# A change to a kernel

A Trainium2 kernel in Tile. Each change is traced through the code before it is run; then its result is given, and at the end why.

## The inputs

From the reference program:

~~~python
D_MODEL = 1024
BATCH = 1
SEQ = 1024
DEPTH = 2
CHUNK = 64
SB_HEADS = 8
SB_HEAD_DIM = D_MODEL // 16
SB_WIDTH = SB_HEADS * SB_HEAD_DIM
SB_BLOCK = 128
HG_HEAD_DIM = D_MODEL // 8
HG_HEADS = 4
HG_WIDTH = HG_HEADS * HG_HEAD_DIM
HG_CHUNK = CHUNK // 4
MIX_WIDTH = SB_WIDTH + HG_WIDTH
IN_WIDTH = 3 * SB_WIDTH + 4 * HG_WIDTH
SPLIT_POINTS = (SB_WIDTH, 2 * SB_WIDTH, 3 * SB_WIDTH,
                3 * SB_WIDTH + HG_WIDTH, 3 * SB_WIDTH + 2 * HG_WIDTH,
                3 * SB_WIDTH + 3 * HG_WIDTH)
CONV_WIDTH = 31
D_FF = 4 * D_MODEL
N_AB = (DEPTH + 1) // 2
N_CONV = DEPTH // 2
RMS_EPS = 1e-6
LN_EPS = 1e-5
kernel_name = "hybrid_stickbreak_hgrn2_conformer_trunk"
_first_inputs = setup_inputs
_narrow_inputs = setup_inputs
~~~

The reference program's inputs, by name, type and shape:

~~~text
x: float32 [1, 1024, 1024]
norm_mix_g: float32 [2, 1024]
norm_ffn_g: float32 [2, 1024]
w_in_ab: float32 [1, 1024, 3584]
w_out_ab: float32 [1, 1024, 1024]
hg_lb_logits: float32 [3, 512]
hg_norm_g: float32 [1, 4, 128]
conv_w_glu: float32 [1, 1024, 2048]
conv_b_glu: float32 [1, 2048]
conv_w_dw: float32 [1, 31, 1024]
conv_b_dw: float32 [1, 1024]
conv_ln_g: float32 [1, 1024]
conv_ln_b: float32 [1, 1024]
conv_w_pw: float32 [1, 1024, 1024]
conv_b_pw: float32 [1, 1024]
w_ff1: float32 [2, 1024, 4096]
w_ff2: float32 [2, 4096, 1024]
final_norm_g: float32 [1024]
~~~

## The kernel

This version passes the check below. Parts that the changes do not touch are left out, as marked.

~~~python
from contextlib import ExitStack
import concourse.bass as bass
import concourse.tile as tile
from concourse import mybir
from concourse.masks import make_identity
from concourse._compat import with_exitstack
F32 = mybir.dt.float32
F32R = mybir.dt.float32r
BF16 = mybir.dt.bfloat16
AF = mybir.ActivationFunctionType
ALU = mybir.AluOpType
PSUM = bass.MemoryType.PSUM
P = 128
D = 1024
T = 1024
H = 512
KT = D // P
# ... lines 18 to 24 stand in the diff
V_BGLU, V_DW, V_BDW, V_LNG, V_LNB, V_BPW, V_FIN = 48, 64, 312, 320, 328, 336, 344
NV = 352
@with_exitstack
def kernel_body(
    ctx: ExitStack,
    tc: tile.TileContext,
    xT: bass.AP,
    vecs: bass.AP,
    w_in: bass.AP,
    w_out: bass.AP,
    w_glu: bass.AP,
    w_pw: bass.AP,
    w_ff1: bass.AP,
    w_ff2: bass.AP,
    out: bass.AP,
):
    nc = tc.nc
    PE, ACT, DVE, POOL = nc.tensor, nc.scalar, nc.vector, nc.gpsimd
    const = ctx.enter_context(tc.tile_pool(name="const", bufs=1))
    wp = ctx.enter_context(tc.tile_pool(name="wp", bufs=3))
    up = ctx.enter_context(tc.tile_pool(name="up", bufs=16))
    hx = ctx.enter_context(tc.tile_pool(name="hx", bufs=2 * KT))
    tp = ctx.enter_context(tc.tile_pool(name="tp", bufs=2))
    pm = ctx.enter_context(tc.tile_pool(name="pm", bufs=2, space=PSUM))
    vec = const.tile([P, NV], F32, name="vec")
    nc.scalar.dma_start(vec, vecs)
    ident = const.tile([P, P], F32, name="ident")
    make_identity(nc, ident)
    ones = const.tile([P, P], F32, name="ones")
    DVE.memset(ones, 1.0)
    nhalf = const.tile([P, 4], F32, name="nhalf")
    POOL.memset(nhalf, -0.5)
    o_dram = [tc.dram_tile([P, T], F32, name=f"o_dram{i}") for i in range(KT)]
    def panel(src, n):
        raw = wp.tile([P, KT * P], F32, tag="wraw", name="wraw", bufs=2)
        nc.sync.dma_start(raw[:, :n], src)
        hl = wp.tile([P, 2, KT * P], F32R, tag="whl", name="whl")
        with tc.high_priority(offset=PRIO):
            ACT.activation(hl[:, 0, :n], raw[:, :n], AF.Copy)
            DVE.tensor_tensor(hl[:, 1, :n], raw[:, :n], hl[:, 0, :n].bitcast(F32), ALU.subtract)
        return hl
    def gemm(ps, hl, mov, koff=0, start=True, stop=True):
        n = len(mov)
        for k in range(n):
            c = slice((k + koff) * P, (k + koff + 1) * P)
            hi, lo = mov[k]
            PE.matmul(ps, hl[:, 0, c], hi, start=start and k == 0, stop=False)
            PE.matmul(ps, hl[:, 0, c], lo, start=False, stop=False)
            PE.matmul(ps, hl[:, 1, c], hi, start=False, stop=stop and k == n - 1)
    def stats(pool, tag, src, count, eps, dst):
        ps = pool.tile([P, H], F32, tag=tag, name="st")
        for c in range(4):
            PE.matmul(ps[:, 2 * c:2 * c + 2], src[:, c * P:(c + 1) * P], ones[:, 0:2],
                      start=True, stop=True, skip_group_check=True)
        m = tp.tile([P, 4], F32, tag="st_m", name="st_m")
        DVE.tensor_scalar(m, ps[:, 0:8:2], 1.0 / count, eps, ALU.mult, ALU.add)
        r = tp.tile([P, 4], F32, tag="st_r", name="st_r")
        POOL.tensor_tensor(r, m, nhalf, ALU.pow)
        t = tp.tile([P, 4], F32, tag="st_t", name="st_t")
        DVE.tensor_tensor(t, r, r, ALU.mult)
        DVE.tensor_tensor(t, t, m, ALU.mult)
        DVE.tensor_scalar(t, t, -0.5, 1.5, ALU.mult, ALU.add)
        DVE.tensor_tensor(r, r, t, ALU.mult)
        pb = pool.tile([P, H], F32, tag=tag, name="stb")
        for c in range(4):
            dg = tp.tile([P, P], F32, tag="st_dg", name="st_dg")
            DVE.tensor_scalar(dg, ident, r[:, c:c + 1], None, ALU.mult)
            PE.matmul(pb[:, c * P:(c + 1) * P], ones, dg, start=True, stop=True, skip_group_check=True)
        ACT.activation(dst, pb, AF.Copy)
    def colsum_sq(src, each=None):
        acc = tp.tile([P, H], F32, tag="acc", name="acc", bufs=1)
        for k in range(KT):
            x = src(k)
            if each is not None:
                each(k, x)
            if k == 0:
                ACT.activation(acc, x, AF.Square)
            else:
                sq = tp.tile([P, H], F32, tag="sq", name="sq")
                ACT.activation(sq, x, AF.Square)
                DVE.tensor_tensor(acc, acc, sq, ALU.add)
        return acc
    def split(t, x):
        ACT.activation(t[:, 0], x, AF.Copy)
        DVE.tensor_tensor(t[:, 1], x, t[:, 0].bitcast(F32), ALU.subtract)
    def utile(name):
        return up.tile([P, 2, H], F32R, tag="u", name=name)
    def parts(ts):
        return [(t[:, 0], t[:, 1]) for t in ts]
    def htile(name):
        return hx.tile([P, H], F32, tag="hx", name=name)
    def scaled(src, gcol, r):
        us = []
        for k in range(KT):
            t = tp.tile([P, H], F32, tag="sq", name="un")
            DVE.scalar_tensor_tensor(t, src(k), vec[:, gcol + k:gcol + k + 1], r, ALU.mult, ALU.mult)
            us.append(utile("u"))
            split(us[k], t)
        return parts(us)
# ... lines 124 to 137 stand in the diff
    mx = wk.tile([P, 4], F32, name="lbmx")
    ex = wk.tile([P, 3, 4], F32, name="lbex")
    DVE.tensor_tensor(mx, lg[:, 0], lg[:, 1], ALU.max)
    DVE.tensor_tensor(mx, mx, lg[:, 2], ALU.max)
    for r in range(3):
        DVE.tensor_tensor(ex[:, r], lg[:, r], mx, ALU.subtract)
    ACT.activation(ex, ex, AF.Exp)
    DVE.tensor_tensor(mx, ex[:, 0], ex[:, 1], ALU.add)
    DVE.tensor_tensor(mx, mx, ex[:, 2], ALU.add)
    DVE.reciprocal(mx, mx)
    DVE.tensor_tensor(lb, ex[:, 0], mx, ALU.mult)
    DVE.tensor_scalar(lbc, lb, -1.0, 1.0, ALU.mult, ALU.add)
    identb = wk.tile([P, P], BF16, name="identb")
    DVE.tensor_copy(identb, ident)
    negm = wk.tile([P, P], BF16, name="negm")
    POOL.memset(negm, 0.0)
    POOL.affine_select(negm, negm, pattern=[[-1, P]], compare_op=ALU.is_gt, fill=-1e30,
                       base=0, channel_multiplier=1)
    cmask = wk.tile([P, P], F32, name="cmask")
    POOL.memset(cmask, 1.0)
    POOL.affine_select(cmask, cmask, pattern=[[1, P]], compare_op=ALU.is_ge, fill=0.0,
                       base=0, channel_multiplier=-1)
    cm = cmask.rearrange("p (b s) -> p b s", s=32)
# ... lines 161 to 323 stand in the diff
                ACT.activation(sT[b:b + s, :, b + s:b + 2 * s], z[b:b + s, :, b + s:b + 2 * s], AF.Copy)
# ... lines 325 to 364 stand in the diff
    def o_out(k, hf):
        def put(t):
            nc.scalar.dma_start(o_dram[k][:, hf * H:(hf + 1) * H], t)
        return put
    def load_o(hf, ks):
        us = {}
        for k in ks:
            raw = wp.tile([P, KT * P], F32, tag="wraw", name="oraw", bufs=2)
            nc.scalar.dma_start(raw[:, :H], o_dram[k][:, hf * H:(hf + 1) * H])
            us[k] = utile("ou")
            split(us[k], raw[:, :H])
        return us
    def project(w, u, hf, bias=None):
        for n in range(KT):
            hl = panel(w[n], D)
            ps = pm.tile([P, H], F32, tag="mm", name="mm")
            gemm(ps, hl, u)
            d = hs(hf)(n)
            with tc.high_priority(offset=PRIO):
                if bias is None:
                    DVE.tensor_tensor(d, d, ps, ALU.add)
                else:
                    DVE.scalar_tensor_tensor(d, ps, vec[:, bias + n:bias + n + 1], d, ALU.add, ALU.add)
    def load_x(hf):
# ... lines 389 to 431 stand in the diff
    cv = ctx.enter_context(tc.tile_pool(name="cv", bufs=1))
    pm2 = ctx.enter_context(tc.tile_pool(name="pm2", bufs=1, space=PSUM))
    def mm():
        return pm2.tile([P, H], F32, tag="mm2", name="mm2", bufs=4)
    def rt():
        return tq.tile([P, H], F32, tag="rbc", name="rbc", bufs=2)
    def norm(hf, gcol):
        r = rt()
        stats(pm2, "st", colsum_sq(hs(hf)), D, 1e-6, r)
        return scaled(hs(hf), gcol, r)
    def mlp_norm(layer, hf):
        return norm(hf, V_FFN + 8 * layer)
    def mlp(layer, hf, u):
        for f0 in range(0, FT, GF):
            hid = []
            for f in range(f0, f0 + GF):
                hl = panel(w_ff1[layer, f], D)
                ps = mm()
                gemm(ps, hl, u)
                with tc.high_priority(offset=PRIO):
                    t = tq.tile([P, H], F32, tag="relu", name="relu")
                    ACT.activation(t, ps, AF.Relu)
                    hh = hid_p.tile([P, 2, H], F32R, tag="hid", name="hid")
                    ACT.activation(hh[:, 0], t, AF.Square)
                    s = tq.tile([P, H], F32, tag="sqr", name="sqr")
                    ACT.activation(s, t, AF.Square)
                    DVE.tensor_tensor(hh[:, 1], s, hh[:, 0].bitcast(F32), ALU.subtract)
                hid.append(hh)
                yield
            for n in range(KT):
                hl = panel(w_ff2[layer, n, :, f0 * P:(f0 + GF) * P], GF * P)
                ps = mm()
                gemm(ps, hl, parts(hid))
                d = hs(hf)(n)
                with tc.high_priority(offset=PRIO):
                    DVE.tensor_tensor(d, d, ps, ALU.add)
                yield
    halo = cv.tile([P, KT, HALO], F32, name="halo")
    def glu(hf, u, c):
        hl = panel(w_glu[KT + c], D)
        pg = pm.tile([P, H], F32, tag="mm", name="pg")
        gemm(pg, hl, u)
        hl = panel(w_glu[c], D)
        pa = pm.tile([P, H], F32, tag="mm", name="pa")
        gemm(pa, hl, u)
        a = cv.tile([P, HALO + H], F32, tag="ay", name="a", bufs=9)
        tg = tq.tile([P, H], F32, tag="tg", name="tg", bufs=1)
        with tc.high_priority(offset=PRIO):
            ACT.activation(tg, pg, AF.Sigmoid, bias=vec[:, V_BGLU + KT + c:V_BGLU + KT + c + 1])
            DVE.scalar_tensor_tensor(a[:, HALO:], pa, vec[:, V_BGLU + c:V_BGLU + c + 1], tg, ALU.add, ALU.mult)
            if hf == 0:
                POOL.memset(a[:, :HALO], 0.0)
                POOL.tensor_copy(halo[:, c], a[:, H:H + HALO])
            else:
                POOL.tensor_copy(a[:, :HALO], halo[:, c])
        return a
    def conv(a, c):
        y = cv.tile([P, HALO + H], F32, tag="ay", name="y", bufs=9)
        y = y[:, :H]
        w = lambda j: vec[:, V_DW + c * NTAP + j:V_DW + c * NTAP + j + 1]
        DVE.tensor_scalar(y, a[:, 0:H], w(0), vec[:, V_BDW + c:V_BDW + c + 1], ALU.mult, ALU.add)
        for j in range(1, NTAP):
            DVE.scalar_tensor_tensor(y, a[:, j:j + H], w(j), y, ALU.mult, ALU.add)
        return y
    def ln_silu(ys):
        acc = tp.tile([P, H], F32, tag="acc", name="lacc", bufs=1)
        DVE.tensor_tensor(acc, ys[0], ys[1], ALU.add)
        for c in range(2, KT):
            DVE.tensor_tensor(acc, acc, ys[c], ALU.add)
        ps = pm2.tile([P, H], F32, tag="st", name="mean")
        PE.matmul(ps, ones, acc, start=True, stop=True)
        mu = tp.tile([P, H], F32, tag="sq", name="mu")
        ACT.activation(mu, ps, AF.Copy, scale=1.0 / D)
        for c in range(KT):
            DVE.tensor_tensor(ys[c], ys[c], mu, ALU.subtract)
        r = rt()
        stats(pm2, "st", colsum_sq(lambda c: ys[c]), D, 1e-5, r)
        res = []
        for c in range(KT):
            DVE.tensor_tensor(ys[c], ys[c], r, ALU.mult)
            DVE.tensor_scalar(ys[c], ys[c], vec[:, V_LNG + c:V_LNG + c + 1],
                              vec[:, V_LNB + c:V_LNB + c + 1], ALU.mult, ALU.add)
            sg = tp.tile([P, H], F32, tag="sq", name="sg")
            ACT.activation(sg, ys[c], AF.Sigmoid)
            DVE.tensor_tensor(sg, ys[c], sg, ALU.mult)
            res.append(utile("cu"))
            split(res[c], sg)
        return parts(res)
    def pw(cu, hf):
        project(w_pw, cu, hf, V_BPW)
    def final(hf):
        r = rt()
        src = hs(hf)
        stats(pm2, "st", colsum_sq(src), D, 1e-6, r)
        for k in range(KT):
            o = tq.tile([P, H], F32, tag="sqr", name="fo")
            DVE.scalar_tensor_tensor(o, src(k), vec[:, V_FIN + k:V_FIN + k + 1], r, ALU.mult, ALU.mult)
            nc.scalar.dma_start(out[:, k, hf * H:(hf + 1) * H], o)
    def steps(gen, n=None):
        for _ in range(n if n is not None else 1000):
            if next(gen, gen) is gen:
                break
    def glu_conv(hf, u, gen, skip):
        ys = []
        for c in range(KT):
            a = glu(hf, u, c)
            ys.append(conv(a, c))
            if c >= skip:
                steps(gen, 4)
        steps(gen, 4 * skip)
        return ys
    ua = mlp_norm(0, 0)
    project(w_out, ou[1], 1)
    m = mlp(0, 0, ua)
    steps(m, 16)
    ub = mlp_norm(0, 1)
    steps(m)
    ug = norm(0, V_MIX + 8)
    m = mlp(0, 1, ub)
    steps(m, 8)
    ys = glu_conv(0, ug, m, 0)
    cu = ln_silu(ys)
    steps(m)
    ug = norm(1, V_MIX + 8)
# ... lines 556 to 560 left out
    steps(m, 24)
    pw(cu, 1)
    ub = mlp_norm(1, 1)
    steps(m)
    final(0)
    m = mlp(1, 1, ub)
    steps(m)
# ... lines 568 to 572 left out
def _cols(v):
    import numpy as np
    return np.ascontiguousarray(v.reshape(-1, P).T)
def layout(inputs):
# ... lines 577 to 579 left out
    for hd in range(8):
        qk = [np.arange(64) + 64 * hd, np.arange(64) + 512 + 64 * hd]
        cols += qk if hd % 2 == 0 else qk[::-1]
    cols = np.concatenate(cols + [np.arange(512) + c for c in (1024, 2048, 1536, 2560, 3072)])
    dw = a["conv_w_dw"][0].T.reshape(KT, P, NTAP).transpose(1, 0, 2).reshape(P, KT * NTAP)
# ... lines 585 to 588 left out
    return {
        "xT": np.ascontiguousarray(a["x"][0].T.reshape(KT, P, T).transpose(1, 0, 2)),
        "vecs": np.ascontiguousarray(vecs),
        "w_in": _panels(a["w_in_ab"][0][:, cols]),
        "w_out": _panels(a["w_out_ab"][0]),
# ... lines 594 to 598 left out
def kernel(**inputs):
# ... lines 600 to 606 left out
    args = [nc.dram_tensor(k, v.shape, _mybir.dt.from_np(v.dtype), kind="ExternalInput").ap()
            for k, v in arrays.items()]
    args.append(nc.dram_tensor("outT", (P, KT, T), F32, kind="ExternalOutput").ap())
# ... lines 610 to 613 left out
    return np.ascontiguousarray(got.transpose(2, 1, 0).reshape(1, T, D))
~~~

## The check

Each version is built for the chip and then run in the instruction-level simulator with its race detector on. The run must end, and the outputs must be finite and agree with the reference within bounds. A version can fail by a data race, a semaphore race, a deadlock, NaN or inf, wrong values, a read of memory that it has not written, or a refusal by the build. The simulator fills memory that was never written with NaN and refuses most reads of bytes that still belong to an earlier tile. Tile gives a tile its slot at its first write; tiles of one tag take their slots in the order in which the code first writes them, while other ready work may be reordered; a deadlock over slots is found when the kernel is built.

## Change 1, to the kernel above

~~~diff
--- before.py
+++ after.py
@@ -18,7 +18,6 @@
 FT = 32
 NTAP = 31
 HALO = NTAP - 1
-WT = 1
 GF = 8
 PRIO = 400
 V_MIX, V_FFN, V_LB, V_HGN = 0, 16, 32, 44
@@ -124,14 +123,23 @@
     s1 = ctx.enter_context(ExitStack())
     wk = s1.enter_context(tc.tile_pool(name="wk", bufs=1))
     pz = s1.enter_context(tc.tile_pool(name="pz", bufs=2, space=PSUM))
-    u0 = []
+    xs = [[htile("xk") for _ in range(KT)] for _ in range(2)]
     for hf in range(2):
-        xs = [htile("xk") for _ in range(KT)]
         for k in range(KT):
-            (nc.scalar if k % 2 else nc.sync).dma_start(xs[k], xT[:, k, hf * H:(hf + 1) * H])
-        rm = wk.tile([P, H], F32, tag="ot", name="rm", bufs=2)
-        stats(pz, "tr", colsum_sq(lambda k: xs[k]), D, 1e-6, rm)
-        u0.append(scaled(lambda k: xs[k], V_MIX, rm))
+            nc.sync.dma_start(xs[hf][k], xT[:, k, hf * H:(hf + 1) * H])
+    us = []
+    for k in range(KT):
+        us.append(utile("u"))
+        g = vec[:, V_MIX + k:V_MIX + k + 1]
+        with tc.high_priority(offset=PRIO):
+            ACT.activation(us[k][:, 0], xs[0][k], AF.Copy, scale=g)
+            DVE.scalar_tensor_tensor(us[k][:, 1], xs[0][k], g, us[k][:, 0].bitcast(F32), ALU.mult, ALU.subtract)
+    u0 = [parts(us), None]
+    rm0 = wk.tile([P, H], F32, name="rm0")
+    stats(pz, "tr", colsum_sq(lambda k: xs[0][k]), D, 1e-6, rm0)
+    rm1 = wk.tile([P, H], F32, tag="ot", name="rm1", bufs=2)
+    stats(pz, "tr", colsum_sq(lambda k: xs[1][k]), D, 1e-6, rm1)
+    u0[1] = scaled(lambda k: xs[1][k], V_MIX, rm1)
     lg = vec[:, V_LB:V_LB + 12].rearrange("p (r h) -> p r h", r=3)
     lb = const.tile([P, 4], F32, name="lb")
     lbc = const.tile([P, 4], F32, name="lbc")
@@ -161,163 +169,182 @@
     POOL.affine_select(cm, cm, pattern=[[-32, 4], [0, 32]], compare_op=ALU.is_ge,
                        fill=0.0, base=0, channel_multiplier=1)
     N_QK, N_V, N_F, N_Q, N_I, N_G = 0, 8, 12, 16, 20, 24
+    wl = {}
+    def w_panel(n):
+        if n not in wl:
+            wl[n] = panel(w_in[n], D)
+        return wl[n]
+    def proj(n, hf, copy=False):
+        ps = pm.tile([P, H], F32, tag="mm", name="mm")
+        gemm(ps, w_panel(n), u0[hf])
+        if hf and not copy:
+            return ps
+        raw = wk.tile([P, H], F32, tag="raw", name="raw", bufs=2)
+        with tc.high_priority(offset=PRIO):
+            if hf:
+                ACT.activation(raw, ps, AF.Copy)
+            else:
+                DVE.tensor_tensor(raw, ps, rm0, ALU.mult)
+        return raw
     kl = wk.tile([P, T], F32R, name="kl")
-    vh = {}
-    def v_proj(pr):
-        hl = panel(w_in[N_V + pr], D)
-        for h in range(2):
-            vh[2 * pr + h] = wk.tile([P, KT, P], F32R, tag="vh", name="vh", bufs=3)
-        for hf in range(2):
-            ps = pm.tile([P, H], F32, tag="mm", name="mm")
-            gemm(ps, hl, u0[hf])
-            raw = wk.tile([P, H], F32, tag="raw", name="raw", bufs=2)
-            with tc.high_priority(offset=PRIO):
-                ACT.activation(raw, ps, AF.Copy)
-            pt = pz.tile([P, 4, P], F32, tag="tr", name="vtr")
-            for c in range(4):
-                PE.transpose(pt[:, c], raw[:, c * P:(c + 1) * P], ident)
-            for h in range(2):
-                dst = vh[2 * pr + h][:, 4 * hf:4 * hf + 4]
-                hi, lo = dst[:, :, 64 * h:64 * h + 64], dst[:, :, 64 - 64 * h:128 - 64 * h]
-                src = pt[:, :, 64 * h:64 * h + 64]
-                ACT.activation(hi, src, AF.Copy)
-                DVE.tensor_tensor(lo, src, hi.bitcast(F32), ALU.subtract)
-    def qk_proj(hd):
-        qs = wk.tile([P, T], F32R, tag="qs", name="qs", bufs=2)
-        kd = wk.tile([P, T], F32R, tag="kd", name="kd", bufs=2)
+    qs, kd, vn, vh = {}, {}, {}, {}
+    def v_proj(pr, hf):
+        if hf == 0:
+            vn[pr] = wk.tile([P, KT, P], F32, tag="vn", name="vn")
+        raw = proj(N_V + pr, hf, copy=True)
+        pt = pz.tile([P, 4, P], F32, tag="tr", name="vtr")
+        for c in range(4):
+            PE.transpose(pt[:, c], raw[:, c * P:(c + 1) * P], ident)
+        ACT.activation(vn[pr][:, 4 * hf:4 * hf + 4], pt, AF.Copy)
+    def qk_proj(hd, hf):
+        if hf == 0:
+            kd[hd] = wk.tile([P, T], F32R, tag="kd", name="kd", bufs=2)
+        qs[hd, hf] = wk.tile([P, H], F32R, tag="qs", name="qs", bufs=3)
         a, b = (slice(0, 64), slice(64, 128)) if hd % 2 == 0 else (slice(64, 128), slice(0, 64))
-        hl = panel(w_in[N_QK + hd], D)
-        for hf in range(2):
-            tk = slice(hf * H, (hf + 1) * H)
-            ps = pm.tile([P, H], F32, tag="mm", name="mm")
-            gemm(ps, hl, u0[hf])
-            with tc.high_priority(offset=PRIO):
-                ACT.activation(kd[b, tk], ps[b], AF.Copy)
-                ACT.activation(qs[a, tk], ps[a], AF.Copy)
-                DVE.tensor_tensor(kl[a, tk], ps[b], kd[b, tk].bitcast(F32), ALU.subtract)
-                DVE.tensor_tensor(qs[b, tk], ps[a], qs[a, tk].bitcast(F32), ALU.subtract)
-            nc.gpsimd.dma_start(kd[a, tk], kd[b, tk])
-        return qs, kd
-    def attn(hd, hf, qs, kd):
+        tk = slice(hf * H, (hf + 1) * H)
+        ps = proj(N_QK + hd, hf)
+        with tc.high_priority(offset=PRIO):
+            ACT.activation(kd[hd][b, tk], ps[b], AF.Copy)
+            ACT.activation(qs[hd, hf][a], ps[a], AF.Copy)
+            DVE.tensor_tensor(kl[a, tk], ps[b], kd[hd][b, tk].bitcast(F32), ALU.subtract)
+            DVE.tensor_tensor(qs[hd, hf][b], ps[a], qs[hd, hf][a].bitcast(F32), ALU.subtract)
+        nc.gpsimd.dma_start(kd[hd][a, tk], kd[hd][b, tk])
+    def v_split(hd):
+        h = hd % 2
+        vh[hd] = wk.tile([P, KT, P], F32R, tag="vh", name="vh", bufs=2)
+        hi, lo = vh[hd][:, :, 64 * h:64 * h + 64], vh[hd][:, :, 64 - 64 * h:128 - 64 * h]
+        src = vn[hd // 2][:, :, 64 * h:64 * h + 64]
+        ACT.activation(hi, src, AF.Copy)
+        DVE.tensor_tensor(lo, src, hi.bitcast(F32), ALU.subtract)
+    def attn(hd, hf):
         rows = slice(0, 64) if hd % 2 == 0 else slice(64, 128)
         other = slice(64, 128) if hd % 2 == 0 else slice(0, 64)
-        ot = wk.tile([P, H], F32, tag="ot", name="ot", bufs=2)
-        av = pz.tile([P, H], F32, tag="av", name="av")
+        live = {}
+        def weights(i):
+            nk = (i + 1) * P
+            be = wk.tile([P, T], F32, tag="be", name="be", bufs=3)
+            ke = wk.tile([P, T], F32, tag="ke", name="ke", bufs=2)
+            q = slice((i % 4) * P, (i % 4 + 1) * P)
+            for c0 in range(0, nk, H):
+                w = min(H, nk - c0)
+                z = pz.tile([P, H], F32, tag="z", name="z")
+                PE.matmul(z[:, :w], qs[hd, hf][:, q], kd[hd][:, c0:c0 + w], start=True, stop=False)
+                if c0 + w == nk:
+                    PE.matmul(z[:, w - P:w], identb, negm, start=False, stop=False, skip_group_check=True)
+                PE.matmul(z[:, :w], qs[hd, hf][rows, q], kl[rows, c0:c0 + w], start=False, stop=True)
+                ACT.activation(ke[:, c0:c0 + w], z[:, :w], AF.Sigmoid, scale=-0.125)
+                ACT.activation(be[:, c0:c0 + w], z[:, :w], AF.Sigmoid, scale=0.125)
+            kr = ke[:, 0:nk][:, ::-1]
+            DVE.tensor_tensor_scan(kr, kr, kr, 1.0, ALU.mult, ALU.min)
+            DVE.tensor_tensor(be[:, 0:nk - 1], be[:, 0:nk - 1], ke[:, 1:nk], ALU.mult)
+            live[i] = be
+        def apply(g, nb, b0):
+            qo = g * 256
+            i0 = 4 * hf + 2 * g
+            pt = pz.tile([P, 2, 256], F32, tag="tr", name="wtr")
+            last = b0 == nb - 2
+            for b in range(2):
+                for i in range(2):
+                    if last and b == 1 and i == 0:
+                        continue
+                    PE.transpose(pt[:, b, i * P:(i + 1) * P],
+                                 live[i0 + i][:, (b0 + b) * P:(b0 + b + 1) * P], ident)
+            wt = wk.tile([P, 2, 2, 256], F32R, tag="wt", name="wt", bufs=2)
+            for bs, cs in ([(slice(0, 2), slice(0, 256))] if not last else
+                           [(slice(0, 1), slice(0, 256)), (slice(1, 2), slice(P, 256))]):
+                ACT.activation(wt[:, 0, bs, cs], pt[:, bs, cs], AF.Copy)
+                DVE.tensor_tensor(wt[:, 1, bs, cs], pt[:, bs, cs],
+                                  wt[:, 0, bs, cs].bitcast(F32), ALU.subtract)
+            def mul(b, part, start, stop):
+                o = P if last and b == 1 else 0
+                PE.matmul(live["av"][:, qo + o:qo + 256], vh[hd][:, b0 + b, :], wt[:, part, b, o:],
+                          start=start, stop=stop, skip_group_check=not (start or stop))
+            mul(0, 0, last, False)
+            mul(1, 0, False, False)
+            mul(1, 1, False, False)
+            mul(0, 1, False, b0 == 0)
+        def begin():
+            if hf == 0:
+                v_split(hd)
+            live["av"] = pz.tile([P, H], F32, tag="av", name="av")
+        def end():
+            ot = wk.tile([P, H], F32, tag="ot", name="ot", bufs=2)
+            ACT.activation(ot[rows], live["av"][other], AF.Copy)
+            DVE.tensor_tensor(ot[rows], live["av"][rows], ot[rows], ALU.add)
+            nc.scalar.dma_start(o_dram[hd // 2][rows, hf * H:(hf + 1) * H], ot[rows])
+        steps = [begin]
         for g in range(2):
-            ws = []
-            for i in (4 * hf + 2 * g, 4 * hf + 2 * g + 1):
-                nk = (i + 1) * P
-                be = wk.tile([P, T], F32, tag="be", name="be", bufs=3)
-                ke = wk.tile([P, T], F32, tag="ke", name="ke", bufs=2)
-                q = slice(i * P, (i + 1) * P)
-                for c0 in range(0, nk, H):
-                    w = min(H, nk - c0)
-                    z = pz.tile([P, H], F32, tag="z", name="z")
-                    PE.matmul(z[:, :w], qs[:, q], kd[:, c0:c0 + w], start=True, stop=False)
-                    if c0 + w == nk:
-                        PE.matmul(z[:, w - P:w], identb, negm, start=False, stop=False,
-                                  skip_group_check=True)
-                    PE.matmul(z[:, :w], qs[rows, q], kl[rows, c0:c0 + w], start=False, stop=True)
-                    ACT.activation(ke[:, c0:c0 + w], z[:, :w], AF.Sigmoid, scale=-0.125)
-                    ACT.activation(be[:, c0:c0 + w], z[:, :w], AF.Sigmoid, scale=0.125)
-                kr = ke[:, 0:nk][:, ::-1]
-                DVE.tensor_tensor_scan(kr, kr, kr, 1.0, ALU.mult, ALU.min)
-                DVE.tensor_tensor(be[:, 0:nk - 1], be[:, 0:nk - 1], ke[:, 1:nk], ALU.mult)
-                ws.append(be)
-            nb = 4 * hf + 2 * g + 2
-            qo = g * 256
-            for b0 in range(nb - 2, -1, -2):
-                pt = pz.tile([P, 2, 256], F32, tag="tr", name="wtr")
-                last = b0 == nb - 2
-                for b in range(2):
-                    for i in range(2):
-                        if last and b == 1 and i == 0:
-                            continue
-                        PE.transpose(pt[:, b, i * P:(i + 1) * P],
-                                     ws[i][:, (b0 + b) * P:(b0 + b + 1) * P], ident)
-                wt = wk.tile([P, 2, 2, 256], F32R, tag="wt", name="wt", bufs=WT)
-                for bs, cs in ([(slice(0, 2), slice(0, 256))] if not last else
-                               [(slice(0, 1), slice(0, 256)), (slice(1, 2), slice(P, 256))]):
-                    ACT.activation(wt[:, 0, bs, cs], pt[:, bs, cs], AF.Copy)
-                    DVE.tensor_tensor(wt[:, 1, bs, cs], pt[:, bs, cs],
-                                      wt[:, 0, bs, cs].bitcast(F32), ALU.subtract)
-                def mul(b, part, start, stop):
-                    o = P if last and b == 1 else 0
-                    PE.matmul(av[:, qo + o:qo + 256], vh[hd][:, b0 + b, :], wt[:, part, b, o:],
-                              start=start, stop=stop, skip_group_check=not (start or stop))
-                mul(0, 0, last, False)
-                mul(1, 0, False, False)
-                mul(1, 1, False, False)
-                mul(0, 1, False, b0 == 0)
-        ACT.activation(ot[rows], av[other], AF.Copy)
-        DVE.tensor_tensor(ot[rows], av[rows], ot[rows], ALU.add)
-        nc.scalar.dma_start(o_dram[hd // 2][rows, hf * H:(hf + 1) * H], ot[rows])
+            i0 = 4 * hf + 2 * g
+            steps += [lambda i=i0: weights(i), lambda i=i0 + 1: weights(i)]
+            steps += [lambda g=g, nb=i0 + 2, b0=b0: apply(g, nb, b0) for b0 in range(i0, -1, -2)]
+        return steps + [end]
     two = lambda t: t.rearrange("p (b two) -> p b two", two=2)
     bc = lambda t, n, s: t.unsqueeze(2).broadcast_to([P, n, s])
-    states = {}
-    def hg_proj(hd, hf, what, hl, t):
-        ps = pm.tile([P, H], F32, tag="mm", name="mm")
-        gemm(ps, hl, u0[hf])
+    hin, carry = {}, {}
+    def hg_proj(hd, what, hf):
+        n = {"f": N_F, "q": N_Q, "i": N_I, "g": N_G}[what] + hd
+        src = proj(n, hf, copy=what == "i")
+        t = None if what == "i" else htile("h" + what)
         with tc.high_priority(offset=PRIO):
             if what == "f":
-                t["f"] = ff = htile("hf")
-                t["k"] = kk = htile("hk")
-                ACT.activation(ff, ps, AF.Sigmoid)
-                DVE.tensor_scalar(ff, ff, lbc[:, hd:hd + 1], lb[:, hd:hd + 1], ALU.mult, ALU.add)
-                DVE.tensor_scalar(kk, ff, -1.0, 1.0, ALU.mult, ALU.add)
+                ACT.activation(t, src, AF.Sigmoid)
+                DVE.tensor_scalar(t, t, lbc[:, hd:hd + 1], lb[:, hd:hd + 1], ALU.mult, ALU.add)
             elif what == "q":
-                t["q"] = htile("hq")
-                ACT.activation(t["q"], ps, AF.Copy)
-            elif what == "i":
-                raw = wk.tile([P, H], F32, tag="raw", name="raw", bufs=2)
-                ACT.activation(raw, ps, AF.Copy)
-            else:
-                t["g"] = htile("hg")
-                ACT.activation(t["g"], ps, AF.Sigmoid)
-                DVE.tensor_tensor(t["g"], t["g"], ps, ALU.mult)
+                ACT.activation(t, src, AF.Copy)
+            elif what == "g":
+                ACT.activation(t, src, AF.Sigmoid)
+                DVE.tensor_tensor(t, t, src, ALU.mult)
         if what == "i":
             pt = pz.tile([P, 4, P], F32, tag="tr", name="itr")
             for c in range(4):
-                PE.transpose(pt[:, c], raw[:, c * P:(c + 1) * P], ident)
-            t["i"] = htile("hi").rearrange("p (c v) -> p c v", c=4)
-            ACT.activation(t["i"], pt, AF.Copy)
-    def hg(hd, hf, t, dst):
-        ff, kk, qd, iv = t["f"], t["k"], t["q"], t["i"]
-        pp = htile("hp")
-        b16 = lambda t: t.rearrange("p (b s) -> p b s", s=16)
-        POOL.memset(pp, 0.0)
-        DVE.tensor_copy(b16(pp)[:, :, 0], b16(ff)[:, :, 0])
-        DVE.memset(b16(ff)[:, :, 0], 0.0)
-        DVE.tensor_tensor_scan(pp, ff, pp, 1.0, ALU.mult, ALU.add)
-        tot = wk.tile([P, 32], F32, tag="tot", name="tot")
-        DVE.tensor_copy(tot, b16(pp)[:, :, 15])
-        DVE.tensor_tensor(qd, qd, pp, ALU.mult)
-        DVE.reciprocal(ff, pp)
-        rtot = wk.tile([P, 16], F32, tag="rtot", name="rtot")
-        DVE.tensor_copy(rtot, b16(ff)[:, 0::2, 15])
-        DVE.tensor_tensor(ff, ff, kk, ALU.mult)
-        b32 = lambda t: t.rearrange("p (b two s) -> p b two s", two=2, s=16)
-        DVE.tensor_tensor(b32(qd)[:, :, 0], b32(qd)[:, :, 0], bc(rtot, 16, 16), ALU.mult)
-        DVE.tensor_tensor(b32(ff)[:, :, 0], b32(ff)[:, :, 0], bc(two(tot)[:, :, 0], 16, 16), ALU.mult)
-        tots = [tot]
-        for lv in range(3):
-            n = 16 >> lv
-            x = wk.tile([P, n], F32, tag=f"tot{n}", name="tots")
-            DVE.tensor_tensor(x, two(tots[-1])[:, :, 0], two(tots[-1])[:, :, 1], ALU.mult)
-            tots.append(x)
-        sT = tp.tile([P, H], F32, tag="acc", name="sT", bufs=1).rearrange("p (c q) -> p c q", c=4)
+                PE.transpose(pt[:, c], src[:, c * P:(c + 1) * P], ident)
+            t = htile("hi").rearrange("p (c v) -> p c v", c=4)
+            ACT.activation(t, pt, AF.Copy)
+        hin[hd, what, hf] = t
+    def hg(hd, hf, dst):
+        L = {}
+        def gates():
+            ff, qd = hin[hd, "f", hf], hin[hd, "q", hf]
+            kk, pp = htile("hk"), htile("hp")
+            DVE.tensor_scalar(kk, ff, -1.0, 1.0, ALU.mult, ALU.add)
+            b16 = lambda t: t.rearrange("p (b s) -> p b s", s=16)
+            POOL.memset(pp, 0.0)
+            DVE.tensor_copy(b16(pp)[:, :, 0], b16(ff)[:, :, 0])
+            DVE.memset(b16(ff)[:, :, 0], 0.0)
+            DVE.tensor_tensor_scan(pp, ff, pp, 1.0, ALU.mult, ALU.add)
+            tot = wk.tile([P, 32], F32, tag="tot", name="tot")
+            DVE.tensor_copy(tot, b16(pp)[:, :, 15])
+            DVE.tensor_tensor(qd, qd, pp, ALU.mult)
+            DVE.reciprocal(ff, pp)
+            L["rtot"] = wk.tile([P, 16], F32, tag="rtot", name="rtot")
+            DVE.tensor_copy(L["rtot"], b16(ff)[:, 0::2, 15])
+            DVE.tensor_tensor(ff, ff, kk, ALU.mult)
+            L["tots"] = [tot]
+            for lv in range(3):
+                n = 16 >> lv
+                x = wk.tile([P, n], F32, tag=f"tot{n}", name="tots")
+                DVE.tensor_tensor(x, two(L["tots"][-1])[:, :, 0], two(L["tots"][-1])[:, :, 1], ALU.mult)
+                L["tots"].append(x)
         def scores():
+            ff, qd = hin[hd, "f", hf], hin[hd, "q", hf]
             z = pz.tile([P, 4, P], F32, tag="z", name="zs")
             for c in range(4):
                 cc = slice(c * P, (c + 1) * P)
                 PE.matmul(z[:, c], ff[:, cc], qd[:, cc], start=True, stop=True, skip_group_check=True)
             return z
-        z = scores()
-        DVE.tensor_tensor(sT, z, cmask.unsqueeze(1).broadcast_to([P, 4, P]), ALU.mult)
-        w32 = lambda t: t.rearrange("p (b s) -> p b s", s=32)
-        DVE.tensor_tensor(w32(qd), w32(qd), bc(two(tot)[:, :, 0], 16, 32), ALU.mult)
-        DVE.tensor_tensor(w32(ff), w32(ff), bc(two(tot)[:, :, 1], 16, 32), ALU.mult)
-        for lv in (1, 2):
+        def level0():
+            ff, qd, tot = hin[hd, "f", hf], hin[hd, "q", hf], L["tots"][0]
+            b32 = lambda t: t.rearrange("p (b two s) -> p b two s", two=2, s=16)
+            DVE.tensor_tensor(b32(qd)[:, :, 0], b32(qd)[:, :, 0], bc(L["rtot"], 16, 16), ALU.mult)
+            DVE.tensor_tensor(b32(ff)[:, :, 0], b32(ff)[:, :, 0], bc(two(tot)[:, :, 0], 16, 16), ALU.mult)
+            L["sT"] = tp.tile([P, H], F32, tag="acc", name="sT", bufs=1).rearrange("p (c q) -> p c q", c=4)
+            z = scores()
+            DVE.tensor_tensor(L["sT"], z, cmask.unsqueeze(1).broadcast_to([P, 4, P]), ALU.mult)
+            w32 = lambda t: t.rearrange("p (b s) -> p b s", s=32)
+            DVE.tensor_tensor(w32(qd), w32(qd), bc(two(tot)[:, :, 0], 16, 32), ALU.mult)
+            DVE.tensor_tensor(w32(ff), w32(ff), bc(two(tot)[:, :, 1], 16, 32), ALU.mult)
+        def level(lv):
+            ff, qd, sT = hin[hd, "f", hf], hin[hd, "q", hf], L["sT"]
             s = 16 << lv
             z = scores()
             for b in range(0, P, 2 * s):
@@ -325,40 +352,56 @@
             nb = H // (2 * s)
             qv = qd.rearrange("p (b two s) -> p b two s", two=2, s=s)
             kv = ff.rearrange("p (b two s) -> p b two s", two=2, s=s)
-            tv = two(tots[lv])
+            tv = two(L["tots"][lv])
             DVE.tensor_tensor(qv[:, :, 1], qv[:, :, 1], bc(tv[:, :, 0], nb, s), ALU.mult)
             DVE.tensor_tensor(kv[:, :, 0], kv[:, :, 0], bc(tv[:, :, 1], nb, s), ALU.mult)
-        pt = pz.tile([P, 4, P], F32, tag="tr", name="ktr")
-        for c in range(4):
-            PE.transpose(pt[:, c], ff[:, c * P:(c + 1) * P], ident)
-        kn = wk.tile([P, H], F32, tag="raw", name="kn", bufs=2).rearrange("p (c d) -> p c d", c=4)
-        ACT.activation(kn, pt, AF.Copy)
-        n = 4 if hf == 0 else 3
-        kv = pz.tile([P, 4, P], F32, tag="tr", name="kv")
-        for c in range(n):
-            PE.matmul(kv[:, c], kn[:, c], iv[:, c], start=True, stop=True, skip_group_check=True)
-        before = [states[hd]] if hf else [None]
-        st = wk.tile([P, 4, P], F32, tag="state", name="state", bufs=2)
-        for c in range(n):
-            if before[-1] is None:
-                DVE.tensor_copy(st[:, c], kv[:, c])
-            else:
-                DVE.scalar_tensor_tensor(st[:, c], before[-1], tots[3][:, c:c + 1], kv[:, c], ALU.mult, ALU.add)
-            before.append(st[:, c])
-        states[hd] = st[:, 3]
-        av = pz.tile([P, 4, P], F32, tag="av", name="ho")
-        for c in range(4):
-            PE.matmul(av[:, c], iv[:, c], sT[:, c], start=True, stop=before[c] is None)
-            if before[c] is not None:
-                PE.matmul(av[:, c], before[c], qd[:, c * P:(c + 1) * P], start=False, stop=True)
-        avf = av.rearrange("p c q -> p (c q)")
-        sq = tp.tile([P, H], F32, tag="sq", name="hsq")
-        ACT.activation(sq, avf, AF.Square)
-        rh = wk.tile([P, H], F32, tag="ot", name="hrh", bufs=2)
-        stats(pz, "tr", sq, P, 1e-6, rh)
-        DVE.scalar_tensor_tensor(rh, avf, vec[:, V_HGN + hd:V_HGN + hd + 1], rh, ALU.mult, ALU.mult)
-        DVE.tensor_tensor(rh, rh, t["g"], ALU.mult)
-        dst(rh)
+        def state():
+            ff, iv = hin[hd, "f", hf], hin[hd, "i", hf]
+            pt = pz.tile([P, 4, P], F32, tag="tr", name="ktr")
+            for c in range(4):
+                PE.transpose(pt[:, c], ff[:, c * P:(c + 1) * P], ident)
+            kn = wk.tile([P, H], F32, tag="raw", name="kn", bufs=2).rearrange("p (c d) -> p c d", c=4)
+            ACT.activation(kn, pt, AF.Copy)
+            n = 4 if hf == 0 else 3
+            kv = pz.tile([P, 4, P], F32, tag="tr", name="kv")
+            for c in range(n):
+                PE.matmul(kv[:, c], kn[:, c], iv[:, c], start=True, stop=True, skip_group_check=True)
+            before = [carry.get(hd)]
+            st = tp.tile([P, H], F32, tag="sq", name="state").rearrange("p (c v) -> p c v", c=4)
+            for c in range(n):
+                if c == 3:
+                    carry[hd] = new = wk.tile([P, P], F32, tag="carry", name="carry")
+                else:
+                    new = st[:, c]
+                if before[-1] is None:
+                    DVE.tensor_copy(new, kv[:, c])
+                else:
+                    DVE.scalar_tensor_tensor(new, before[-1], L["tots"][3][:, c:c + 1], kv[:, c],
+                                             ALU.mult, ALU.add)
+                before.append(new)
+            L["before"] = before
+        def output():
+            qd, iv, before = hin[hd, "q", hf], hin[hd, "i", hf], L["before"]
+            av = pz.tile([P, 4, P], F32, tag="av", name="ho")
+            for c in range(4):
+                PE.matmul(av[:, c], iv[:, c], L["sT"][:, c], start=True, stop=before[c] is None)
+                if before[c] is not None:
+                    PE.matmul(av[:, c], before[c], qd[:, c * P:(c + 1) * P], start=False, stop=True)
+            L["av"] = av.rearrange("p c q -> p (c q)")
+            sq = tp.tile([P, H], F32, tag="sq", name="hsq")
+            ACT.activation(sq, L["av"], AF.Square)
+            L["rh"] = wk.tile([P, H], F32, tag="ot", name="hrh", bufs=2)
+            stats(pz, "tr", sq, P, 1e-6, L["rh"])
+        def finish():
+            rh = L["rh"]
+            DVE.scalar_tensor_tensor(rh, L["av"], vec[:, V_HGN + hd:V_HGN + hd + 1], rh, ALU.mult, ALU.mult)
+            DVE.tensor_tensor(rh, rh, hin[hd, "g", hf], ALU.mult)
+            dst(rh)
+        return [gates, level0, lambda: level(1), lambda: level(2), state, output, finish]
+    def merge(*lists):
+        todo = sorted(((i + 0.5) / len(x), j, i) for j, x in enumerate(lists) for i in range(len(x)))
+        for _, j, i in todo:
+            lists[j][i]()
     ht = [[None] * KT, [None] * KT]
     def hs(hf):
         return lambda k: ht[hf][k]
@@ -389,43 +432,36 @@
         for n in range(KT):
             ht[hf][n] = htile("ht")
             nc.scalar.dma_start(ht[hf][n], xT[:, n, hf * H:(hf + 1) * H])
-    NS = {"f": N_F, "q": N_Q, "i": N_I, "g": N_G}
-    qkt = {}
-    def head(hd):
-        qkt[hd] = qk_proj(hd)
-    def attend(hd):
-        attn(hd, 0, *qkt[hd])
-        attn(hd, 1, *qkt[hd])
-    for pr in range(3):
-        v_proj(pr)
-        head(2 * pr)
-        attend(2 * pr)
-        hl, t = {}, ({}, {})
-        for what, hf in (("f", 0), ("q", 0), ("i", 0), ("f", 1), ("q", 1), ("i", 1), ("g", 0), ("g", 1)):
-            if hf == 0:
-                hl[what] = panel(w_in[NS[what] + pr], D)
-            hg_proj(pr, hf, what, hl[what], t[hf])
-        head(2 * pr + 1)
-        hg(pr, 0, t[0], o_out(4 + pr, 0))
-        hg(pr, 1, t[1], o_out(4 + pr, 1))
-        attend(2 * pr + 1)
-    v_proj(3)
-    head(6)
-    attend(6)
-    head(7)
-    attend(7)
-    t = ({}, {})
+    def halves(f, *a):
+        return [lambda hf=hf: f(*a, hf) for hf in range(2)]
+    def h_steps(hd, what):
+        return sum((halves(hg_proj, hd, w) for w in what), [])
+    def first(fs):
+        return [f[0] for f in fs] + [f[1] for f in fs]
+    for f in first([halves(v_proj, 0), halves(qk_proj, 0), halves(hg_proj, 0, "f")]):
+        f()
+    for f in h_steps(0, "qig"):
+        f()
     ou = [None, None]
+    for j in range(7):
+        u, odd = divmod(j, 2)
+        panels = halves(qk_proj, j + 1)
+        if u < 3:
+            panels += halves(v_proj, u + 1) + h_steps(u + 1, "q") if odd else h_steps(u + 1, "f")
+            if odd:
+                panels += h_steps(u + 1, "ig")
+        merge(attn(j, 0) + attn(j, 1), hg(u, odd, o_out(4 + u, odd)), panels)
+    merge(attn(7, 0))
     for hf in range(2):
-        for what in "fqig":
-            hg_proj(3, hf, what, panel(w_in[NS[what] + 3], D), t[hf])
-    for hf in range(2):
-        ou[hf] = load_o(hf, (0, 1, 2, 4, 5, 6, 3))
-        ou[hf][7] = utile("ou")
-        hg(3, hf, t[hf], lambda x: split(ou[hf][7], x))
-        ou[hf] = parts([ou[hf][k] for k in range(KT)])
+        us = load_o(hf, (0, 1, 2, 4, 5, 6, 7) if hf == 0 else (0, 1, 2, 4, 5, 6))
+        if hf:
+            us[7] = utile("ou")
+            merge(hg(3, 1, lambda x: split(us[7], x)), attn(7, 1))
         load_x(hf)
-    project(w_out, ou[0], 0)
+        us.update(load_o(hf, (3,)))
+        ou[hf] = parts([us[k] for k in range(KT)])
+        if hf == 0:
+            project(w_out, ou[0], 0)
     s1.close()
     tq = ctx.enter_context(tc.tile_pool(name="tq", bufs=2))
     hid_p = ctx.enter_context(tc.tile_pool(name="hid", bufs=9))
~~~

### Trace

1. The hunks in order:
   - `WT` goes.
   - The prologue takes 16 `xk` tiles. Half 0 gets unnormalised `us`, with `rm0` applied later; half 1 still uses `scaled`.
   - Projection, attention and HGRN become per-half steps. Tags: `vn` (1 buffer), `vh` (2), `qs` (3 half tiles), `kd` (2), `wt` (2), `carry` (1); `state` moves to `sq`.
   - `merge` interleaves the step lists.
   - The driver is rewritten around `merge`, `load_o`, `load_x`.

2. Names. Is `WT` still read? `wt` now has `bufs=2`, so no printed line reads it. `steps` inside `attn` is a local list, apart from the later function. The lambdas bind `i=i0`, `g=g`, `b0=b0`, `hf=hf`. `halves(hg_proj, 0, "f")` calls `hg_proj(0, "f", hf)`, matching its signature. `us` is rebound later, but `parts(us)` was already evaluated.

3. Deferred norm. `us` holds x·g, high part plus remainder. The projection mixes features within one token column, and `rm0` depends only on that column, so `DVE.tensor_tensor(raw, ps, rm0, ALU.mult)` equals the old order up to rounding. `proj` multiplies for every half-0 projection and half 1 uses normalised `u0[1]`, so no projection misses it. The AP `scale=g` is a per-partition ACT operand, which the Trainium skill lists. The builder's handling of an AP scale with Copy is not printed; a small risk stays.

4. PSUM: `tr`, `z`, `av` at 2 banks each plus `mm` at 2 make 8. POOL touches `pp` and stats tiles, all SBUF. In half 0, `qk_proj` subtracts SBUF `raw[b]` and `kd[b]`, which start at the same partition, so no two-quadrant VectorE input pair arises.

5. SBUF is near its limit; in bytes per partition, with small tiles padded to 32:
   - const 1408+512+512+96 = 2528; `wp` 8192+24576 = 32768; `up` 65536; `hx` 32768; `tp` 192+1024+2048+4096 = 7360. Subtotal 140960.
   - `wk` large tiles: rm0 2048, ot 4096, raw 4096, kl 4096, vn 4096, kd 8192, qs 6144, vh 8192, be 12288, ke 8192, wt 8192 = 69632.
   - `wk` small tiles: masks 1024, lbmx/lbex 96, tot family 320, carry 512 = 1952.
   - Total 212544 with `wk` open. The Trainium skill's SBUF page gives 224 less 16 KiB, about 208 KiB or 212992. It fits, narrowly. The old sum was 212032, so growth is 512. Any unseen reservation above that narrow margin would break this, so a little doubt stays.

6. Does `hx` (16 slots) run out? `xs` fills it and dies after the prologue's readers. Head 0 then holds f, q, i, g twice: 8. At j=0, `hk`, `hp` and two f tiles make 12. At j=1 the four tiles of half 0 are gone: 4+2, plus `hk`/`hp` 2, plus q, i, g pairs 6 = 14. The pattern repeats through j=5. At the tail, `load_x(0)` takes 8 beside head 3's four half-1 tiles; `hg(3, 1)` adds 2 for 14. `load_x(1)` follows it, for 16 exactly. It fits with slots taken from a free pool.

7. `vn` has one buffer. Can `v_proj(u+1, 0)` overwrite `vn[u]` before `v_split(2u+1)` reads it? `attn(j,0)` has 9 steps and `attn(j,1)` 13, so `begin` sits at 0.5/22 = 0.023. Odd j has 10 panel steps, with v at 2.5/10 = 0.25. The read comes first, and the tile's release orders the new write. `vh` has two buffers for heads j and j+1; `vh[7]` lives through both tail halves with no successor.

8. `qs` has three slots. At odd j, `qs[j,0]`, `qs[j,1]` and `qs[j+1,0]` fill them, and `qs[j+1,1]` is traced at 1.5/10 = 0.15. The last reader of `qs[j,0]` is `weights(3)`, step 5, at 5.5/22 = 0.25. So the new tile comes ahead in code of the reader that frees its slot. Is this a cycle? `weights(2)` and `weights(3)` need `kd[j]`, earlier `qs`, `kl` columns 0 to 511 and slots of `z`, `be`, `ke`. The stalled half-1 write concerns `kl` columns 512 to 1023 in the other partition half. `be(3)` needs `be(0)` freed by `apply` at 0.159, which needs only `tr`, `wt`, `av` and `vh[j]`. `level0` at 0.214 takes a `z` slot and reads finished gates. None awaits the stalled writer, which holds just one `mm` bank. At 0.25, `weights(3)` ties with `v_proj`, and list index 0 goes first. Other ready work may proceed past the stalled write, so the slot frees. At even j, 1.5/4 = 0.375 comes after the reader.

9. `kd`: `kd[j+1]` needs `kd[j-1]`, finished in the previous merge. `kl` rows alternate by parity, so head j+1 writes rows that head j does not read.

10. `be` with three: be(4) and be(5) are used by `apply`, be(6) takes the third, and be(7) waits for that earlier `apply`. `wt` is written and consumed inside one `apply`. Its unwritten last quarter, `b == 1` columns 0 to 127, is skipped by `o = P`.

11. `av`: attention half 0 ends at 8.5/22 = 0.386, and half 1 first writes at 12.5/22 = 0.568. `ho` runs from 0.786 to 0.929. Two banks suffice. Within attention, g=1's start clears bits after g=0 stopped at `b0 == 0`, so no open partial sum is lost. `ho` shares no tile with it.

12. HGRN state: half 0 sends c=3 to `carry[hd]`; half 1 starts with it and runs c=0 to 2. `st[:, 3]` is never written; `output` reads `before[0]` to `before[3]`, at most `st[:, 2]`, so it is never read. `carry` has one buffer, and the next head's write follows half 1's `output`. `st` and `hsq` are two `sq` tiles, matching `bufs=2`. `sT` holds the single `acc` until `output`, and nothing else takes `acc` between. `kk` reads `ff` before the memset of its first columns.

13. `raw` is two slots, each consumed inside its step. Three weight panels are open in the `first` prologue, equal to `whl`'s three. Later panels use both halves consecutively.

14. Tail: `o_dram[7]` half 0 is written at j=6 by `o_out(7, 0)`; half 1 goes straight to `us[7]`. `o_dram[3]` is loaded after `attn(7, hf)`. The `u` slots for `ou[0]` come from finished `u0` tiles, and so do the eight for `ou[1]`. Every key 0 to 7 exists before `parts`.

15. No fault is found. The riskiest new access is the write of `qs[j+1, 1]` before its slot's last reader in code. It closes on `PE.matmul(z[:, :w], qs[hd, hf][rows, q], kl[rows, c0:c0 + w], start=False, stop=True)`, whose inputs do not depend on that write. The remaining doubts are the narrow space margin and Copy's AP scale at build. The forecast is a pass.

Verdict before the run: it passes the check (chance of passing: 79 in 100).

### Result

The version passed the check.

## Why change 1 passed

A near version deadlocked:

~~~text
DeadlockException: Deadlock detected!
Tile ht_5052 (needed by I-5053, InstDMACopy from kernel.py::434) is waiting for a slot of tag 'hx' of pool 'hx' (bufs=16); all of that tag's slots are held by hf_3493, hg_4202, hi_4048, hq_3893, ht_4745, ht_4747, ht_4749, ht_4751, ht_4753, ht_4755, ht_4757, ht_4759, ht_5044, ht_5046, ht_5048, ht_5050.
If the tiles on a line above must be live at the same time, raise bufs= for their tag or give some of them another tag.
  line 646, in kernel: with _tile.TileContext(nc) as tc:
~~~

From that version to this one:

~~~diff
--- before.py
+++ after.py
@@ -455,8 +455,8 @@
     for hf in range(2):
         us = load_o(hf, (0, 1, 2, 4, 5, 6, 7) if hf == 0 else (0, 1, 2, 4, 5, 6))
-        load_x(hf)
         if hf:
             us[7] = utile("ou")
             merge(hg(3, 1, lambda x: split(us[7], x)), attn(7, 1))
+        load_x(hf)
         us.update(load_o(hf, (3,)))
         ou[hf] = parts([us[k] for k in range(KT)])
~~~

The easiest place to break is tag `hx`, 16 slots, in the tail loop. At its second trip the pool holds eight `ht` tiles of half 0 and head 3's half-1 `f`, `q`, `i`, `g`: 12. The passing code runs `merge(hg(3, 1, lambda x: split(us[7], x)), attn(7, 1))` first. `gates` adds `hk` and `hp`, making 14. When `hg` has finished, those six can be released, and `load_x(hf)` needs eight: 8 + 8 = 16 exactly.

The near version calls `load_x(hf)` before `if hf:`. Its message lists the holders: `hf_3493`, `hg_4202`, `hi_4048`, `hq_3893`, then eight `ht` tiles from `ht_4745` to `ht_4759`, and four more from `ht_5044` to `ht_5050`. That is 4 + 8 + 4 = 16, and `ht_5052` waits. The four head-3 tiles leave only after `hg(3, 1, …)`. That step needs its own `hk` and `hp`, which are first written later than the `ht` tiles in code order, so they cannot go ahead of the stalled load. The rule is stated in the check: tiles of one tag are first written in code order. The message confirms the full tag.

The build raised the exception, so no program reached a chip.

The trace in hindsight. The forecast was right. Step 6 decided it: "`load_x(1)` follows it, for 16 exactly" is the count that the near version violates. Step 15 ranked the early `qs` write as riskiest, though the near run broke on `hx`, a place that step 6 had already closed.

Two details are false. Step 8: "At even j, 1.5/4 = 0.375" fails for j=6, where `panels` holds two steps and the position is 1.5/2 = 0.75, still after the reader. Step 10: "unwritten last quarter" is the third quarter of each part, `b == 1` columns 0 to 127.

The pass settles step 5's doubt about space and step 3's doubt about `scale=g` with Copy at build; step 8's freedom to run past the stalled write also held.

To carry over. When a change moves a tile load relative to the step that consumes other tiles of the same tag, count the tag's live tiles in code order at that point, including tiles which the later step must still allocate before it can release any.
